# A change to a kernel

A Trainium2 kernel in raw Bass. Each change is traced through the code before it is run; then its result is given, and at the end why.

## The inputs

From the reference program:

~~~python
D_MODEL = 1024
BATCH = 1
SEQ = 512
DEPTH = 2
EPS = 1e-6
NEG_INF = -1e30
FORCE = 1e4
HEAD_DIM = 64
D_MIX = D_MODEL
GDN_HEADS = D_MIX // 4 // HEAD_DIM
GDN_WIDTH = GDN_HEADS * HEAD_DIM
GDN_CONV = 4
GDN_CHUNK = 64
NSA_HEADS = D_MIX // 2 // HEAD_DIM
NSA_WIDTH = NSA_HEADS * HEAD_DIM
NSA_KV_HEADS = 2
NSA_GROUP = NSA_HEADS // NSA_KV_HEADS
NSA_KV_WIDTH = NSA_KV_HEADS * HEAD_DIM
CMP_STRIDE = 16
CMP_LEN = 2 * CMP_STRIDE
SLC_BLOCK = 64
N_SELECT = 16
WINDOW = 512
Q_BLOCK = 128
CONV_WIDTH = D_MIX - GDN_WIDTH - NSA_WIDTH
CONV_GROUPS = 4
CONV_K = 3
ROPE_THETA = 500000.0
ROT_DIM = HEAD_DIM // 4
D_FF = ((8 * D_MODEL + 3 * 256 - 1) // (3 * 256)) * 256
IN_SIZES = (GDN_WIDTH, GDN_WIDTH, GDN_WIDTH, GDN_WIDTH, GDN_HEADS, GDN_HEADS,
            NSA_WIDTH, NSA_KV_WIDTH, NSA_KV_WIDTH, NSA_KV_WIDTH, NSA_KV_WIDTH, NSA_KV_WIDTH, NSA_KV_WIDTH,
            3 * NSA_HEADS, CONV_WIDTH, CONV_WIDTH, CONV_WIDTH)
D_IN = sum(IN_SIZES)
def setup_inputs(seed: int = 0) -> dict:
    key = jax.random.key(seed)
    ks = jax.random.split(key, 20)
    f32 = jnp.float32
    nrm = lambda k, shp, sc: jax.random.normal(k, shp, f32) * sc
    gain = lambda k, shp: 1.0 + 0.02 * jax.random.normal(k, shp, f32)
    dt = jnp.exp(jax.random.uniform(ks[5], (DEPTH, GDN_HEADS), f32) * (jnp.log(0.1) - jnp.log(0.001)) + jnp.log(0.001))
    return {
        "x": nrm(ks[0], (BATCH, SEQ, D_MODEL), 1.0),
        "positions": jnp.tile(jnp.arange(SEQ, dtype=jnp.int32)[None, :], (BATCH, 1)),
        "attn_norm": gain(ks[1], (DEPTH, D_MODEL)),
        "w_in": nrm(ks[2], (DEPTH, D_MODEL, D_IN), D_MODEL ** -0.5),
        "gdn_conv_w": nrm(ks[3], (DEPTH, GDN_CONV, 3 * GDN_WIDTH), GDN_CONV ** -0.5),
        "gdn_a_log": jnp.log(jax.random.uniform(ks[4], (DEPTH, GDN_HEADS), f32, 1.0, 16.0)),
        "gdn_dt_bias": dt + jnp.log(-jnp.expm1(-dt)),
        "gdn_norm": gain(ks[6], (DEPTH, HEAD_DIM)),
        "nsa_q_norm": gain(ks[7], (DEPTH, HEAD_DIM)),
        "nsa_k_norm": gain(ks[8], (DEPTH, 3, HEAD_DIM)),
        "nsa_cmp_pe": nrm(ks[9], (DEPTH, 2, CMP_LEN, HEAD_DIM), 0.1),
        "nsa_cmp_w1": nrm(ks[10], (DEPTH, 2, CMP_LEN * HEAD_DIM, HEAD_DIM), (CMP_LEN * HEAD_DIM) ** -0.5),
        "nsa_cmp_w2": nrm(ks[11], (DEPTH, 2, HEAD_DIM, HEAD_DIM), HEAD_DIM ** -0.5),
        "conv_w": nrm(ks[12], (DEPTH, CONV_K, CONV_WIDTH), CONV_K ** -0.5),
        "w_out": nrm(ks[13], (DEPTH, D_MIX, D_MODEL), D_MIX ** -0.5),
        "ffn_norm": gain(ks[14], (DEPTH, D_MODEL)),
        "w_gate_up": nrm(ks[15], (DEPTH, D_MODEL, 2 * D_FF), D_MODEL ** -0.5),
        "w_down": nrm(ks[16], (DEPTH, D_FF, D_MODEL), D_FF ** -0.5),
    }
def setup_inputs(seed=0):
    import zlib
    import numpy as np
    out = dict(_drawn_inputs(seed))
    spreads = {}
    factors = {'gdn_norm': 6.793, 'nsa_q_norm': 8.0, 'nsa_k_norm': 8.0, 'ffn_norm': 2.808}
    for name, (base, spread) in spreads.items():
        noise = np.random.default_rng([zlib.crc32(name.encode()), seed]).standard_normal(out[name].shape)
        drawn = base * np.exp(spread * noise) if base else spread * noise
        out[name] = __import__('jax').numpy.asarray(drawn.astype(out[name].dtype))
    for name, factor in factors.items():
        out[name] = (out[name] * factor).astype(out[name].dtype)
    return out
~~~

## The kernel

This version passes the check below. Parts that the changes do not touch are left out, as marked.

~~~python
from collections import namedtuple
from contextlib import ExitStack
import numpy as np
import concourse.bass as bass
from concourse import mybir
F32 = mybir.dt.float32
F32R = mybir.dt.float32r
BF16 = mybir.dt.bfloat16
I32 = mybir.dt.int32
ALU = mybir.AluOpType
ACT = mybir.ActivationFunctionType
AX = mybir.AxisListType.X
P = 128
EPS = 1e-6
NEG = -1e30
HEAD = 64
# ... lines 17 to 20 left out
SLOT = 288
# ... lines 22 to 36 left out
    def at(self, name, value, layer):
        return self[name], layer * PER_LAYER.get(name, 0) + value
PER_LAYER = {
    "A": 4, "Dm": 32, "Lmask": 1, "PcT": 2, "TD": 128, "a_hi": 22, "a_lo": 22, "cadd": 4, "cexp": 1,
    "cfac": 1, "cmax": 1, "cmem": 1, "cmp": 3, "cmp_hid": 1, "cmp_kn": 1, "cmp_th": 1, "cmp_u": 1, "cmx": 1,
    "conv": 6, "conv_w": 96, "cprob": 2, "cpt": 2, "cpv": 4, "csc": 2, "cy": 6, "d_in": 64, "d_out": 16, "dabs": 4, "dexp": 4,
    "ev_act": 24, "ev_dve": 10, "exp": 64, "g": 1, "gT": 6, "gback": 6, "gcum": 1, "geg": 1, "geg2": 1, "gexp": 1,
# ... lines 44 to 56 stand in the diff
        self.engine, self.sem, self.n = engine, sem, 0
    def __call__(self, instruction):
        self.n += 1
        instruction.then_inc(self.sem, 1)
        self.engine.wait_ge(self.sem, self.n)
def trunk(nc, A, out):
    T, D = A["x"].shape[1:]
    DEPTH = A["w_in"].shape[0]
    DFF = A["w_down"].shape[1]
    NT, KD = T // P, D // P
    GH, NH, NG = D // 4 // HEAD, D // 2 // HEAD, 2
    GW, NW, KW = GH * HEAD, NH * HEAD, NG * HEAD
    NC = T // CMP_STRIDE - 1
    NW1 = NC + 2
    FT = DFF // P // 2
    assert (T, D, GH, NH) == (512, 1024, 4, 8) and FT * 2 * P == DFF
    o = np.cumsum([0, GW, GW, GW, GW, GH, GH, NW] + [KW] * 6 + [3 * NH, GW, GW, GW]).tolist()
    GQ, GK, GV, GZ, GB, GA, NQ, KC, VC, KS, VS, KWN, VWN, NGT, CB, CC, CX = o[:17]
    CHUNKS = [("gq", GQ, 256, "C"), ("gk", GK, 256, "C"), ("gv", GV, 256, "C"),
              ("zg", GZ, 264, "T"), ("kvs", KS, 256, "T"), ("kvw", KWN, 280, "T"),
# ... lines 77 to 83 stand in the diff
    N_CHUNKS = FFN0 + 2 * PER_HALF
    GROUPS = [(c, g, "dve" if CHUNKS[c][0] in ("gq", "gk", "gv", "cx", "cb") else "act")
              for c in range(N_IN) for g in range(2 if CHUNKS[c][3] == "C" else NT)]
    IN_BANKS = 3
    def in_bank(n):
        return n % IN_BANKS
    def emptied(n):
        e = GROUPS[n][2]
        return e, sum(1 for x in GROUPS[:n + 1] if x[2] == e)
    with ExitStack() as ctx:
        def sb(name, shape, dt=F32):
            return ctx.enter_context(nc.sbuf_tensor(name, shape, dt))
        ctx.enter_context(nc.allow_non_contiguous_dma(reason="small transposed parameter loads"))
        S = Semaphores(nc, ctx)
        ident, tri = sb("ident", [P, P]), sb("tri", [P, P])
# ... lines 99 to 107 left out
        st = sb("st", [P, 9, 32])
        gbuf = sb("gbuf", [P, NT, 8])
        gsc = sb("gsc", [P, 9, NT * GH])
        ngt = sb("ngt", [P, NT, 3 * NH])
        peb = sb("peb", [P, 2])
        vcr = sb("vcr", [P, P])
# ... lines 114 to 129 left out
        whi, wlo = sb("w_hi", [P, 2, KD * SLOT], F32R), sb("w_lo", [P, 2, KD * SLOT], F32R)
# ... lines 131 to 134 left out
        ft = ffn.enter_context(nc.sbuf_tensor("ffn_tmp", [P, 4, T], F32))
# ... lines 136 to 138 left out
        ps = ctx.enter_context(nc.psum_tensor("ps", [P, 8, 512], F32))
        def at(off, *shape):
            v = arena[:, off:off + int(np.prod(shape))]
            if len(shape) == 2:
                return v.rearrange("p (a b) -> p a b", a=shape[0])
            if len(shape) == 3:
                return v.rearrange("p (a b c) -> p a b c", a=shape[0], b=shape[1])
            if len(shape) == 4:
                return v.rearrange("p (a b c d) -> p a b c d", a=shape[0], b=shape[1], c=shape[2])
            return v
        junk = at(19456, D)
        rb = at(15360, T)
# ... lines 151 to 162 left out
        TD, TDT = at(11264, NT * GH, P), at(13312, NT * GH, P)
# ... lines 164 to 182 left out
        vnew = at(3072, GW)
        jq = at(20488, 2, NW)
        rot = at(20488, 3, NT * NH * HALF)
        zt = at(16384, NT, GW)
        nq2 = pbuf[:, 0:NT * NW].rearrange("p (t c) -> p t c", t=NT)
# ... lines 188 to 192 left out
        d_in = nc.dram_tensor("diag_in", [4, 16, 32, 32], F32).ap()
        d_out = nc.dram_tensor("diag_out", [2, 4, 16, 32, 32], F32).ap()
        def slot(buf, c, kt, w):
            return buf[:, c % 2, 0:kt * w].rearrange("p (k n) -> p k n", k=kt)
        def chunk_shape(c):
# ... lines 198 to 204 stand in the diff
            if t:
                act.wait_ge(S["ssq_first"], t)
            nc.scalar.activation(junk, x[:, t, :], ACT.Square, accum_out=st[:, 8, t:t + 1]).then_inc(S["ssq_first"], 1)
        def norm_square_half(act, n, l):
            half, t = divmod(n, NT)
            if n:
                act.wait_ge(*S.at("ssq_next", n, l))
            nc.scalar.activation(junk[:, 0:D // 2], x[:, t, half * D // 2:(half + 1) * D // 2], ACT.Square,
                                 accum_out=st[:, 8, n:n + 1]).then_inc(S["ssq_next"], 1)
        def norm_square_part(act, n, l):
# ... lines 215 to 221 stand in the diff
            V = nc.vector
            chain(V.tensor_scalar(y.bitcast(I32), v.bitcast(I32), -0.5, RSQRT_SEED, ALU.mult, ALU.add))
            for _ in range(3):
                chain(V.tensor_tensor(t, y, y, ALU.mult))
                chain(V.scalar_tensor_tensor(out=t, in0=t, scalar=-0.5, in1=v, op0=ALU.mult, op1=ALU.mult))
                chain(V.scalar_tensor_tensor(out=y, in0=t, scalar=1.5, in1=y, op0=ALU.add, op1=ALU.mult))
        def input_roots(dve, chain, l):
            a, b, y, w = (st[:, 8, 4 * i:4 * i + 4] for i in range(4))
# ... lines 230 to 234 left out
            chain(nc.vector.tensor_scalar(b, a, 1.0 / D, EPS, ALU.mult, ALU.add))
# ... lines 236 to 250 left out
        def load_gains(sp, l):
            p = prm[l]
            sp.dma_start(p.an[:], A["attn_norm"][l].rearrange("(k p) -> p k", p=P)).then_inc(S["norm_gains"], 16)
        def load_params(sp, l):
            p = prm[l]
            sp.dma_start(p.fn[:], A["ffn_norm"][l].rearrange("(k p) -> p k", p=P)).then_inc(S["ffn_gains"], 16)
# ... lines 257 to 270 left out
            for i, (dst, src) in enumerate(params):
                sp.dma_start(dst, src).then_inc(S["conv_w" if i < 6 else "params"], 16)
        def sync_setup(sp):
            sp.dma_start(st[:, 0, 0:NT].bitcast(I32), A["positions"].rearrange("o (t p) -> p (o t)", p=P)
                         ).then_inc(S["pos_in"], 16)
            for t in range(NT):
                if t == NT - 1:
                    load_gains(sp, 0)
                sp.dma_start(x[:, t, :], A["x"][0, t * P:(t + 1) * P, :]).then_inc(S[f"x_in{t}"], 16)
            for c in range(2):
                _, c0, w, _ = CHUNKS[c]
# ... lines 282 to 300 left out
        def vector_setup(dve, chain):
# ... lines 302 to 308 left out
            c1 = 6.28125
# ... lines 310 to 312 left out
            for i, shift in ((0, np.pi / 2), (1, 0.0)):
# ... lines 314 to 317 left out
                for cst in (c1, c2, c3):
# ... lines 319 to 325 left out
                norm_square(act, t)
        def mm_count(c):
            n = 0
            for i in range(c + 1):
# ... lines 330 to 341 stand in the diff
            return v // 2, v % 2, s
        def tiles_of(s):
            return ((0, 1), (2,), (3,))[s]
        def bank_of(k):
# ... lines 346 to 348 left out
        def exps_before(k):
            return 8 * (k // 3) + (0, 4, 6)[k % 3]
        def width(s):
            return 512 if s == 2 else 384
        def prob_of(k, a, i):
            w = width(k % 3)
            c0 = a * w + (P if i == 1 else 0)
            return prob[k % 6][:, c0:c0 + (i + 1) * P]
# ... lines 357 to 362 left out
        HOPS = 5
        def hop_step(s):
            pair, rest = divmod(s, 2 * HOPS)
# ... lines 366 to 378 left out
        def diag_blocks(queue, blocks):
            for b in blocks:
                for s, dst in ((1, TDT), (0, TD)):
                    queue.dma_start(dst[32 * b:32 * b + 32, :, 32 * b:32 * b + 32],
                                    d_out[s, b].rearrange("q i j -> i q j")).then_inc(S["TD"], 16)
        def sync_layer(sp, l):
            for c in range(2, N_CHUNKS):
                sp.wait_ge(*S.at("w_lo", c - 1, l))
                kt, w = chunk_shape(c)
                if c < N_IN:
# ... lines 389 to 403 stand in the diff
                        n0 = (f * FT + i) * P
                        src = A["w_gate_up"][l].rearrange("(k p) n -> p k n", p=P)
                        sp.dma_start(slot(raw, c, kt, w)[:, :, 0:P], src[:, :, n0:n0 + P]).then_inc(S[f"w_in{c % 2}"], 16)
                        src = src[:, :, DFF + n0:DFF + n0 + P]
                        dst = slot(raw, c, kt, w)[:, :, P:2 * P]
                    else:
                        ch, (k0, _) = (i - FT) // 3, DOWN[(i - FT) % 3]
                        r0 = (f * FT + k0) * P
                        src = A["w_down"][l][r0:r0 + kt * P].rearrange("(k p) n -> p k n", p=P)[:, :, ch * 512:ch * 512 + 512]
                        dst = slot(raw, c, kt, w)
                sp.dma_start(dst, src).then_inc(S[f"w_in{c % 2}"], 16)
                if c == 8:
                    sp.wait_ge(*S.at("A", NT, l))
# ... lines 417 to 424 left out
                    for k in range(2):
                        sp.dma_start(w1c[:, k], A["nsa_cmp_w1"][l, k].rearrange("(m p) j -> p m j", p=P)
                                     ).then_inc(S["w1"], 16)
# ... lines 428 to 435 left out
                if c == FFN0 and l + 1 < DEPTH:
                    load_gains(sp, l + 1)
                    load_params(sp, l + 1)
            if l + 1 < DEPTH:
                for c in range(2):
                    sp.wait_ge(*S.at("w_lo", N_CHUNKS - 1 + c, l))
                    _, c0, w, _ = CHUNKS[c]
# ... lines 443 to 452 stand in the diff
                for t in range(NT):
                    pe.wait_ge(S[f"x_in{t}"], 16)
                    for k in range(4):
                        mm = input_block(t, k)
                        if t == NT - 1:
                            mm.then_inc(S["hps0"], 1)
                for k in range(4, KD):
# ... lines 460 to 463 left out
            def tile_transposes(t, m):
                pe.wait_ge(*S.at("x_down", 12 + t + 1, m - 1))
                if t == 0:
                    pe.wait_ge(*S.at("hlo0", 4, m))
                for k in range(4, KD):
                    mm = input_block(t, k)
                    if t == NT - 1:
                        mm.then_inc(S["hps0"], 1)
            def root_rows():
                pe.wait_ge(*S.at("rstd0", 1, l))
# ... lines 474 to 487 stand in the diff
                pe.wait_ge(*S.at("w_hi", 1, l))
                for half in range(2):
                    for g in range(2):
                        if half == 0 and l:
                            pe.wait_ge(*S.at("x_down", 12 + g + 1, l - 1))
                        for ready, part in ((S.at("hhi0", 0, l), 0), (S.at("hlo0", 0, l), 1)):
                            for k in range(4 * half, 4 * half + 4):
                                pe.wait_ge(ready[0], ready[1] + k + 1)
                                nc.tensor.matmul(ps[:, in_bank(g), :], W[0][:, k, g * P:(g + 1) * P], h[part][:, k, :],
                                                 start=part == 0 and k == 0, stop=False)
                        if half == 0 and g == 0 and l:
                            tile_transposes(NT - 1, l)
                pe.wait_ge(*S.at("w_lo", 1, l))
                for g in range(2):
                    three_pass(ps[:, in_bank(g), :], lambda b, k: W[b][:, k, g * P:(g + 1) * P], lambda b, k: h[b][:, k, :],
                               2, range(KD), False, True, S["mm"])
                    if g == 0:
                        root_rows()
            def three_pass(out_ap, a, b, part, kts, first, last, sem=None):
                ab, bb = ((0, 0), (0, 1), (1, 0))[part]
                for i, k in enumerate(kts):
                    mm = nc.tensor.matmul(out_ap, a(ab, k), b(bb, k), start=first and i == 0,
                                          stop=last and i == len(kts) - 1)
                if sem is not None:
                    mm.then_inc(sem, 1)
            def in_group(n, part):
# ... lines 514 to 517 left out
                if part == 0:
                    if g == 0:
                        pe.wait_ge(*S.at("w_lo", c + 1, l))
# ... lines 521 to 523 left out
                W = (slot(whi, c, KD, w), slot(wlo, c, KD, w))
# ... lines 525 to 533 left out
            def cmp_first():
                pe.wait_ge(*S.at("ev_act", 14, l))
                pe.wait_ge(*S.at("w1", 32, l))
                pe.wait_ge(*S.at("A", NT, l))
# ... lines 538 to 545 left out
            def cmp_second():
                pe.wait_ge(*S.at("cmp_hid", 1, l))
                for k in range(2):
                    for g in range(NG):
                        rows = slice(k * HEAD, (k + 1) * HEAD)
# ... lines 551 to 554 left out
            def cmp_third():
                pe.wait_ge(*S.at("cmp_kn", 1, l))
                nc.tensor.transpose(ps[:, 3, 0:NC], kcn[0:NC, 0, :], ident[0:NC, 0:NC]).then_inc(S["cmp"], 1)
# ... lines 558 to 564 left out
            def gdn_back(i, bank):
# ... lines 566 to 572 left out
                for t in range(NT):
                    src = qd[:, t, (i % 2) * P:(i % 2 + 1) * P] if i >= 4 else gtm[:, t, i * P:(i + 1) * P]
                    mm = nc.tensor.transpose(ps[:, bank, t * P:(t + 1) * P], src, ident[:])
                mm.then_inc(S["gback"], 1)
            def gdn_cumsum():
                pe.wait_ge(*S.at("g", 1, l))
                nc.tensor.matmul(ps[:, 7, 0:16], tri[:], gsc[:, 0, :], start=True, stop=True)
                nc.tensor.matmul(ps[:, 7, 16:32], ones[:], gsc[:, 0, :], start=False, stop=True,
                                 skip_group_check=True).then_inc(S["gsum"], 1)
            def gdn_grams(t):
# ... lines 583 to 593 left out
                cols = slice(t * P, (t + 1) * P)
                for par in range(2):
                    rows = slice(par * HEAD, (par + 1) * HEAD)
# ... lines 597 to 599 left out
                for par in range(2):
                    rows = slice(par * HEAD, (par + 1) * HEAD)
# ... lines 602 to 706 left out
            def cmp_scores(half):
                pe.wait_ge(*S.at("qnT", 2 + 2 * half, l))
                pe.wait_ge(*S.at("qlo", 1, l))
                for m in (2 * half, 2 * half + 1):
                    for t in range(NT):
                        c0 = (m % 2 * 4 + t) * 64
# ... lines 713 to 727 left out
            def scores(k):
# ... lines 729 to 743 left out
                for i in tiles_of(s):
                    n, c0 = max(256, (i + 1) * P), 256 if i == 1 else 0
                    for part in range(3):
                        for a in range(2):
                            rows = slice(a * HEAD, (a + 1) * HEAD)
# ... lines 749 to 754 left out
                for i in tiles_of(s):
                    c0 = 256 if i == 1 else 0
                    for a in range(2):
                        if i == 0:
                            mm = nc.tensor.matmul(ps[:, b0 + a, 0:256], identb[:], negm[:], start=False, stop=True,
                                                  skip_group_check=True)
# ... lines 761 to 775 left out
            def pv(v):
# ... lines 777 to 779 left out
                elif br == 0:
                    pe.wait_ge(*S.at("mix_lo", p, l))
                for s in range(3):
# ... lines 783 to 786 left out
                    for i, j, n, b in pieces:
                        for g in range(NG):
                            rows, v0 = slice(g * HEAD, (g + 1) * HEAD), br * 256 + P + g * HEAD
# ... lines 790 to 793 left out
            def cmp_pv(p):
                rows = slice(p // 2 * HEAD, (p // 2 + 1) * HEAD)
                if p == 0:
                    pe.wait_ge(*S.at("PcT", 2, l))
                nc.tensor.matmul(ps[:, 6, :], vcr[rows, :], PcT[rows, p % 2, :],
                                 start=False, stop=True, skip_group_check=True).then_inc(S["cpv"], 1)
            def recur_first(t):
# ... lines 801 to 809 left out
                mm.then_inc(S["wS"], 1)
            def recur_second(t):
                pe.wait_ge(*S.at("vnew", t + 1, l))
                pe.wait_ge(*S.at("qkmask", 1, l))
                for j in range(2):
                    nc.tensor.matmul(ps[:, 7, j * P:(j + 1) * P], kdec[:, t, j * P:(j + 1) * P], vnew[:, j * P:(j + 1) * P],
                                     start=(j == 0), stop=True, skip_group_check=True)
                for j in range(2):
                    nc.tensor.matmul(ps[:, 7, 256 + j * P:256 + (j + 1) * P], qdT[:, j, t * P:(t + 1) * P], state[:, j, :],
                                     start=False, stop=False, skip_group_check=True)
                for h in range(GH):
                    c0 = 256 + h * HEAD
                    mm = nc.tensor.matmul(ps[:, 7, c0:c0 + HEAD], qkT[:, t * GH + h, :], vnew[:, h * HEAD:(h + 1) * HEAD],
                                          start=False, stop=True, skip_group_check=True)
                mm.then_inc(S["oS"], 1)
            def gdn_out(m):
                pe.wait_ge(*S.at("og", NT, l))
                if m == 1:
                    pe.wait_ge(*S.at("mixg_lo", 1, l))
                for t in range(NT):
# ... lines 830 to 856 stand in the diff
            for m in (1, 2):
                query_transposes(m)
            for k in range(N_SLOTS + 4):
                if k < N_SLOTS:
# ... lines 861 to 874 left out
                    recur_first(RECUR_SLOTS.index(k))
                if k - 1 in RECUR_SLOTS:
                    recur_second(RECUR_SLOTS.index(k - 1))
                if k == N_SLOTS + 3:
# ... lines 879 to 917 stand in the diff
                    c, cnt = FFN0 + f * PER_HALF + i, f * FT + i
                    if cnt == 0:
                        ffn_first()
                        continue
                    pe.wait_ge(*S.at("w_lo", c + 1, l))
                    W = (slot(whi, c, KD, 256), slot(wlo, c, KD, 256))
                    h = (hhi, hlo)
                    for s in range(2):
                        if i >= 2:
                            pe.wait_ge(*S.at("up_mul" if s else "gsc", cnt - 1, l))
# ... lines 928 to 934 stand in the diff
                    for q, (k0, kn) in enumerate(DOWN):
                        c = FFN0 + f * PER_HALF + FT + ch * 3 + q
                        pe.wait_ge(*S.at("w_lo", c + 1, l))
                        if ch == 0:
                            pe.wait_ge(*S.at("a_lo", f * FT + k0 + kn, l))
                        W = (slot(whi, c, kn, 512), slot(wlo, c, kn, 512))
                        a = (ahi, alo)
                        for t in range(NT):
                            if q == 0 and f == 0 and ch == 0 and t == 0:
                                pe.wait_ge(*S.at("rb", 1, l))
                            if q == 0 and f == 1 and ch == 0:
                                pe.wait_ge(*S.at("x_down", t + 1, l))
                            for part in range(3):
                                three_pass(ps[:, (4 if ch == 0 else 0) + t, :],
                                           lambda b, k: a[b][:, k0 + k, t * P:(t + 1) * P], lambda b, k: W[b][:, k, :],
                                           part, range(kn), q == 0 and part == 0, q == 2 and part == 2,
                                           S["mm"] if part == 2 else None)
                            if l + 1 < DEPTH and f == 1 and ch == 1:
                                if q == 0 and t == 0:
                                    pe.wait_ge(*S.at("x_down", 12, l))
# ... lines 955 to 960 left out
        def scalar_layer(act, l):
            def split_hi(c, l=l):
                if c >= N_CHUNKS:
                    c, l = c - N_CHUNKS, l + 1
                if l == DEPTH:
                    return
                if c < 2:
                    act.wait_ge(S[f"prefetched{c}"], 16 * (l + 1))
                    if l:
                        act.wait_ge(*S.at("mm", mm_count(N_CHUNKS - 2 + c), l - 1))
                else:
                    act.wait_ge(*S.at(f"w_in{c % 2}", 16 * loads(c), l))
                    act.wait_ge(*S.at("mm", mm_count(c - 2), l))
                kt, w = chunk_shape(c)
                nc.scalar.activation(whi[:, c % 2, 0:kt * w], raw[:, c % 2, 0:kt * w], ACT.Copy).then_inc(S["w_hi"], 1)
            def raw_hi(c):
                act.wait_ge(*S.at("ffn_gains", 16, l))
                for k in (2 * c, 2 * c + 1):
                    act.wait_ge(*S.at("hps1", k + 1, l))
                    nc.scalar.activation(hhi[:, k, :], ps[:, k % 4, :], ACT.Copy, scale=prm[l].fn[:, k:k + 1]
                                         ).then_inc(S["hhi1"], 1)
            def ev(dst, src, scale=1.0):
                return nc.scalar.activation(dst, src, ACT.Copy, scale=scale)
            def empty_group(n):
# ... lines 985 to 989 left out
                if name == "cmp":
                    if g == 0:
                        act.wait_ge(*S.at("vbs", 1, l))
# ... lines 993 to 996 left out
                    for gg in range(2):
                        rows = slice(gg * HEAD, (gg + 1) * HEAD)
# ... lines 999 to 1057 left out
            for n in range(len(GROUPS)):
                c, g, e = GROUPS[n]
                last = n + 1 == len(GROUPS) or GROUPS[n + 1][0] != c
# ... lines 1061 to 1143 left out
                if n == 25:
                    act.wait_ge(*S.at("cmp", 2, l))
                    for b in range(4):
                        cols = slice(b % 2 * HEAD, (b % 2 + 1) * HEAD)
                        i = ev(vcr[32 * b:32 * b + NC, cols], ps[0:NC, 7, cols])
                    i.then_inc(S["vcr"], 1)
# ... lines 1150 to 1162 left out
            for br in range(2):
                act.wait_ge(*S.at("kps", br + 1, l))
                ev(hlo[:, br, :], ps[:, K_BANKS[br], :]).then_inc(S["khi"], 1)
            def unroped_T(m):
                act.wait_ge(*S.at("qnps", m + 1, l))
                ev(qnT[:, m, :], ps[:, QN_BANKS[m], :]).then_inc(S["qnT"], 1)
            def query_hi(m):
                act.wait_ge(*S.at("qps", m + 1, l))
                ev(hhi[:, m, :], ps[:, Q_BANKS[m], :]).then_inc(S["qhi"], 1)
            def exp(k, a):
                s = k % 3
                if a == 0:
                    act.wait_ge(*S.at("nmax", k + 1, l))
                    if k >= 6:
                        act.wait_ge(*S.at("ptr", 2 * (k - 5), l))
                for i in tiles_of(s):
                    col = att_at(k) + (2 * a + i if s == 0 else a)
                    c0 = 256 if i == 1 else 0
                    nc.scalar.activation(prob_of(k, a, i), ps[:, bank_of(k) + a, c0:c0 + (i + 1) * P], ACT.Exp,
                                         bias=att[:, 0, col:col + 1], accum_out=att[:, 1, col:col + 1]).then_inc(S["exp"], 1)
            def evacuate(k):
# ... lines 1184 to 1186 left out
                ev(pT_of(k, 1), ps[:, 5, 0:width(k % 3)]).then_inc(S["pTa"], 1)
            def mix_hi(p):
                act.wait_ge(*S.at("cpv", p + 1, l))
                ev(ahi[:, 2 + p, :], ps[:, 6, :]).then_inc(S["mix_hi"], 1)
# ... lines 1191 to 1197 left out
            for k in range(N_SLOTS + LAG_TRANSPOSE):
# ... lines 1199 to 1208 left out
                if k == N_SLOTS + 1:
                    act.wait_ge(*S.at("pv", 7, l))
                    split_hi(13)
# ... lines 1212 to 1214 left out
                if k in CMP_SLOTS:
                    par = CMP_SLOTS.index(k)
                    act.wait_ge(*S.at("cpt", par + 1, l))
                    ev(PcT[:, par, :], ps[:, 7, :]).then_inc(S["PcT"], 1)
# ... lines 1219 to 1221 left out
                if k in (OG_SLOT + 2, OG_SLOT + 3):
                    m = k - OG_SLOT - 2
                    ev(ahi[:, 6 + m, :], ccb[:, m, :]).then_inc(S["mixc_hi"], 1)
                if k in OUT_SLOTS:
                    m = OUT_SLOTS.index(k)
                    act.wait_ge(*S.at("ogT", m + 1, l))
# ... lines 1228 to 1248 stand in the diff
                    split_hi(c + 2)
                    act.wait_ge(*S.at("gsc", cnt + 1, l))
                    nc.scalar.activation(ft[:, cnt % 2, :], ft[:, cnt % 2, :], ACT.Silu).then_inc(S["silu"], 1)
                    act.wait_ge(*S.at("up_mul", cnt + 1, l))
                    ev(ahi[:, i, :], ft[:, 2 + cnt % 2, :]).then_inc(S["a_hi"], 1)
                for i in range(FT, PER_HALF):
                    c = FFN0 + f * PER_HALF + i
                    if c + 2 <= N_CHUNKS:
                        split_hi(c + 2)
                    if l + 1 < DEPTH and f == 1 and i == FT + 3:
# ... lines 1259 to 1262 left out
            if l + 1 < DEPTH:
                for t in range(NT):
                    act.wait_ge(*S.at("x_down", 12 + t + 1, l))
                    if t < NT - 1:
                        norm_square_half(act, NT + t, l)
        def pool_layer(pool, chain, l):
            def split_lo_quarter(c, i):
                if i == 0:
                    pool.wait_ge(*S.at("w_hi", c + 1, l))
# ... lines 1272 to 1275 left out
                if i == 3:
                    ins.then_inc(S["w_lo"], 1)
            def split_lo(c, l=l):
# ... lines 1279 to 1282 left out
                pool.wait_ge(*S.at("w_hi", c + 1, l))
                kt, w = chunk_shape(c)
                nc.gpsimd.tensor_tensor(wlo[:, c % 2, 0:kt * w], raw[:, c % 2, 0:kt * w],
                                        whi[:, c % 2, 0:kt * w].bitcast(F32), ALU.subtract).then_inc(S["w_lo"], 1)
# ... lines 1287 to 1309 left out
            scaled(qd, gtm[:, :, 0:GW], 3).then_inc(S["qdec"], 1)
            scaled(kbe, gtm[:, :, GW:2 * GW], 4)
            scaled(kdec, gtm[:, :, GW:2 * GW], 5)
            scaled(vb, gtm[:, :, 2 * GW:3 * GW], 1).then_inc(S["vbs"], 1)
# ... lines 1314 to 1326 left out
            pool.wait_ge(*S.at("zth", 1, l))
# ... lines 1328 to 1385 left out
        def vector_layer(dve, chain, l):
# ... lines 1387 to 1389 left out
            def raw_lo(c):
                for k in (2 * c, 2 * c + 1):
                    dve.wait_ge(*S.at("hhi1", k + 1, l))
                    V.scalar_tensor_tensor(out=hlo[:, k, :], in0=ps[:, k % 4, :], scalar=prm[l].fn[:, k:k + 1],
                                           in1=hhi[:, k, :].bitcast(F32), op0=ALU.mult, op1=ALU.subtract
                                           ).then_inc(S["hlo1"], 1)
# ... lines 1396 to 1431 left out
            def cmp_norm(piece):
# ... lines 1433 to 1444 left out
                if piece == 2:
                    newton()
                    newton()
                    for g in range(NG):
                        cols = slice(g * HEAD, (g + 1) * HEAD)
# ... lines 1450 to 1455 left out
            def cmp_keys():
                dve.wait_ge(*S.at("cmp", 3, l))
                for g in range(NG):
                    rows = slice(g * HEAD, (g + 1) * HEAD)
# ... lines 1460 to 1486 left out
            def gate_sums():
# ... lines 1488 to 1493 left out
                for par in range(2):
                    rows = slice(par * HEAD, (par + 1) * HEAD)
# ... lines 1496 to 1529 left out
            def diag_merge():
# ... lines 1531 to 1549 left out
                for s in range(2):
                    for half in range(2):
                        src, c = t3[half * HEAD:(half + 1) * HEAD], slice(8 * half, 8 * half + 8)
# ... lines 1553 to 1601 left out
            def hop_dve(s):
# ... lines 1603 to 1609 left out
                else:
                    dst, inv = {1: (cYT, TD), 2: (cY2, TD), 3: (cYT, TDT)}[i]
# ... lines 1612 to 1737 left out
                V.tensor_reduce(att[:, 0, col:col + n], v, AX, ALU.max, negate=True).then_inc(S["nmax"], 1)
# ... lines 1739 to 1747 left out
            def mix_lo(p):
                dve.wait_ge(*S.at("mix_hi", p + 1, l))
                lo_part(alo[:, MIX_LO[2 + p], :], ps[:, 6, :], ahi[:, 2 + p, :], S["mix_lo"])
            def recurrence(t, part):
                if part == 0:
                    dve.wait_ge(*S.at("wS", t + 1, l))
                    V.tensor_tensor(vnew, vb[:, t, :], ps[:, 7, 0:GW], ALU.subtract).then_inc(S["vnew"], 1)
# ... lines 1755 to 1782 left out
            def lo_part(dst, full, hi, done):
                V.tensor_tensor(dst, full, hi.bitcast(F32), ALU.subtract).then_inc(done, 1)
# ... lines 1785 to 1788 left out
            for k in range(N_SLOTS + LAG_TRANSPOSE):
# ... lines 1790 to 1815 left out
                if k in (OG_SLOT + 6, OG_SLOT + 7):
                    m = k - OG_SLOT - 6
                    dve.wait_ge(*S.at("mixc_hi", m + 1, l))
                    lo_part(alo[:, MIX_LO[6 + m], :], ccb[:, m, :], ahi[:, 6 + m, :], S["mixc_lo"])
                if k in OUT_SLOTS:
                    m = OUT_SLOTS.index(k)
# ... lines 1822 to 1837 stand in the diff
                    c, cnt = FFN0 + f * PER_HALF + i, f * FT + i
# ... lines 1839 to 1850 stand in the diff
                for ch in range(2):
                    c = FFN0 + f * PER_HALF + FT + ch * 3 + 2
                    for t in range(NT):
                        dve.wait_ge(*S.at("mm", mm_count(c - 1) + t + 1, l))
                        xs = x[:, t, ch * 512:(ch + 1) * 512]
                        V.scalar_tensor_tensor(out=xs, in0=ps[:, (4 if ch == 0 else 0) + t, :], scalar=st[:, 8, 24 + t:25 + t],
                                               in1=xs, op0=ALU.mult, op1=ALU.add).then_inc(S["x_down"], 1)
                    if l + 1 < DEPTH and f == 1 and ch == 0:
                        dve.wait_ge(*S.at("norm_gains", 16, l + 1))
                        input_lo(dve, range(4), l + 1)
        with nc.Block() as block:
            @block.sync
            def _(sp):
                sync_setup(sp)
                for l in range(DEPTH):
# ... lines 1866 to 1905 left out
~~~

## The check

Each version is built for the chip and then run in the instruction-level simulator with its race detector on. The run must end, and the outputs must be finite and agree with the reference within bounds. A version can fail by a data race, a semaphore race, a deadlock, NaN or inf, wrong values, a read of memory that it has not written, or a refusal by the build. The simulator fills memory that was never written with NaN and refuses most reads of bytes that still belong to an earlier tile. The race detector takes semaphore waits and drains, with what follows from them, as order. Queue order serves between TensorE's matmuls and transposes, except in the row-tile case below; on another engine it does not order a compute instruction's write after an earlier compute instruction's read, whatever the distance. It also counts as data races, when nothing orders them, two engines on one PSUM bank and 32-partition quadrant, reads included; two matmuls from different row tiles of one tiling mode into one bank and quadrant; and two Pool instructions in which different Q7 cores both read or both write the same 16 partitions, the cores being counted from each operand's start partition. A wait on an engine's compute instruction covers its earlier compute instructions. Most reads of SBUF or PSUM bytes last written under another tensor's name are refused, padding included.

## Change 1, to the kernel above

~~~diff
--- before.py
+++ after.py
@@ -44,13 +44,13 @@
     "gexp1": 1, "gln": 1, "gr": 4, "gram": 4, "gsq": 1, "gsum": 1, "gtm": 6, "gtr": 6, "gy": 1, "gsc": 22, "hhi0": 8, "hhi1": 8,
     "hlo0": 8, "hlo1": 8, "hop": 20, "hop_act": 8, "hop_dve": 16, "hps0": 8,
     "hps1": 8, "inverse": 24, "kcT": 1, "kgain": 2, "khi": 2, "klo": 2, "kn": 1, "kps": 2, "kred": 2, "ksq": 2, "mix_hi": 4,
-    "mix_lo": 4, "mixc_hi": 2, "mixc_lo": 2, "mixg_hi": 2, "mixg_lo": 2, "mm": 142, "ngth": 1, "nmax": 24, "nq2": 4,
+    "mix_lo": 4, "mixc_hi": 2, "mixc_lo": 2, "mixg_hi": 2, "mixg_lo": 2, "mm": 136, "ngth": 1, "nmax": 24, "nq2": 4,
     "norm_gains": 16, "ffn_gains": 16, "oS": 4, "rb": 1, "rbps": 1, "rstd0": 1, "rstd1": 1, "rbt": 1, "rbtps": 1, "rb2": 1, "unscaled": 2, "oall": 1, "og": 4, "ogT": 2, "ored": 1, "oroot": 1, "osq": 1, "pTa": 24, "pTd": 24,
     "params": 160, "pscaled": 48, "ptr": 48, "pv": 8, "qdec": 1, "qhi": 4, "qkmask": 1, "qkn": 1, "qlo": 4, "qn": 4,
     "qnT": 4, "qnps": 4, "qps": 4, "qred": 4, "qrms": 1, "qseed": 1, "qsq": 4, "roped": 1, "scan": 1, "score": 24,
     "silu": 22, "ssq1": 8, "ssq_next": 8, "state": 4, "szero": 1, "tdzero": 1, "img_act": 2, "img_dve": 4, "imgzero": 1, "solved": 1, "vprod": 1, "up_mul": 22,
     "vbs": 1, "vcr": 1, "vnew": 4, "w1": 32, "wS": 4, "w_hi": 50, "w_in0": 656, "w_in1": 656, "w_lo": 50, "x_down": 16,
-    "x_res": 16, "zgate": 1, "zth": 1,
+    "x_res": 8, "zgate": 1, "zth": 1,
 }
 class Chain:
     def __init__(self, engine, sem):
@@ -77,7 +77,9 @@
               ("cmp", KC, 256, "C"), ("cc", CC, 256, "C"), ("nq0", NQ, 256, "T"), ("nq1", NQ + 256, 256, "T"),
               ("cx", CX, 256, "C"), ("cb", CB, 256, "C")]
     N_IN = len(CHUNKS)
-    N_OUT = D // 256
+    N_OUT = 2 * (D // 512)
+    OUT_KS = ((2, 3, 6, 7), (0, 1, 4, 5))
+    OUT_BANKS = ((2, 3, 0, 1), (4, 5, 6, 7))
     DOWN = [(0, 4), (4, 4), (8, FT - 8)]
     PER_HALF = FT + 2 * len(DOWN)
     FFN0 = N_IN + N_OUT
@@ -198,7 +200,7 @@
             if c < N_IN:
                 return KD, CHUNKS[c][2]
             if c < FFN0:
-                return KD, 256
+                return KD // 2, 512
             i = (c - FFN0) % PER_HALF
             return (KD, 256) if i < FT else (DOWN[(i - FT) % 3][1], 512)
         def norm_square(act, t):
@@ -215,7 +217,7 @@
             part, t = divmod(n, NT)
             if n:
                 act.wait_ge(*S.at("ssq1", n, l))
-            c0, c1 = ((0, 768), (768, D))[part]
+            c0, c1 = ((0, D // 2), (D // 2, D))[part]
             nc.scalar.activation(junk[:, 0:c1 - c0], x[:, t, c0:c1], ACT.Square,
                                  accum_out=st[:, 8, 16 + n:17 + n]).then_inc(S["ssq1"], 1)
         def rsqrt(chain, y, v, t):
@@ -330,12 +332,14 @@
                 if i < N_IN:
                     n += 2 if CHUNKS[i][3] == "C" else NT
                 elif i < FFN0:
-                    n += NT
+                    n += NT if (i - N_IN) % 2 else 1
                 else:
                     n += 2 if (i - FFN0) % PER_HALF < FT else NT
             return n
+        def ffn_bank(cnt, s):
+            return (2 * (cnt % FT % 2) if cnt else 4) + s
         def loads(c):
-            return sum(4 if N_IN <= i < FFN0 else 2 if i >= FFN0 and (i - FFN0) % PER_HALF < FT else 1
+            return sum(3 if N_IN <= i < FFN0 else 2 if i >= FFN0 and (i - FFN0) % PER_HALF < FT else 1
                        for i in range(2 + c % 2, c + 1, 2))
         def slot_of(k):
             v, s = divmod(k, 3)
@@ -389,15 +393,17 @@
                     src = A["w_in"][l].rearrange("(k p) n -> p k n", p=P)[:, :, CHUNKS[c][1]:CHUNKS[c][1] + w]
                     dst = slot(raw, c, kt, w)
                 elif c < FFN0:
-                    n0 = (c - N_IN) * 256
+                    pair, half = divmod(c - N_IN, 2)
+                    cols = slice(pair * 512, (pair + 1) * 512)
                     dst = slot(raw, c, kt, w)
-                    src = A["w_out"][l].rearrange("(k p) n -> p k n", p=P)[:, :, n0:n0 + 256]
-                    sp.dma_start(dst[:, 0:2, :], src[:, 0:2, :]).then_inc(S[f"w_in{c % 2}"], 16)
+                    nsa, plain = ((0, 2), (2, 0))[half]
                     for g in range(NG):
-                        rows = A["w_out"][l][GW + g * NW // 2:GW + (g + 1) * NW // 2, n0:n0 + 256]
-                        sp.dma_start(dst[g * HEAD:(g + 1) * HEAD, 2:6, :], rows.rearrange("(m d) n -> d m n", d=HEAD)
+                        r0 = GW + g * NW // 2 + half * 2 * HEAD
+                        rows = A["w_out"][l][r0:r0 + 2 * HEAD, cols]
+                        sp.dma_start(dst[g * HEAD:(g + 1) * HEAD, nsa:nsa + 2, :], rows.rearrange("(m d) n -> d m n", d=HEAD)
                                      ).then_inc(S[f"w_in{c % 2}"], 16)
-                    src, dst = src[:, 6:8, :], dst[:, 6:8, :]
+                    src = A["w_out"][l].rearrange("(k p) n -> p k n", p=P)[:, (6, 0)[half]:(8, 2)[half], cols]
+                    dst = dst[:, plain:plain + 2, :]
                 else:
                     f, i = divmod(c - FFN0, PER_HALF)
                     if i < FT:
@@ -443,10 +449,12 @@
                     sp.dma_start(slot(raw, c, KD, w),
                                  A["w_in"][l + 1].rearrange("(k p) n -> p k n", p=P)[:, :, c0:c0 + w]).then_inc(S[f"prefetched{c}"], 16)
         def sync_finish(sp):
-            for t in range(NT):
-                sp.wait_ge(*S.at("x_down", 12 + t + 1, DEPTH - 1))
-                sp.dma_start(out[0, t * P:(t + 1) * P, :], x[:, t, :]).then_inc(S["stored"], 16)
-            sp.wait_ge(S["stored"], 16 * NT)
+            for half in range(2):
+                cols = slice(half * D // 2, (half + 1) * D // 2)
+                for t in range(NT):
+                    sp.wait_ge(*S.at("x_down", 8 + 4 * half + t + 1, DEPTH - 1))
+                    sp.dma_start(out[0, t * P:(t + 1) * P, cols], x[:, t, cols]).then_inc(S["stored"], 16)
+            sp.wait_ge(S["stored"], 32 * NT)
         def tensor_layer(pe, l):
             def first_transposes():
                 pe.wait_ge(S["consts"], 1)
@@ -474,14 +482,22 @@
                 for t in range(NT):
                     mm = nc.tensor.transpose(ps[:, 6, t * P:(t + 1) * P], st[:, 8, 8 + t:9 + t].broadcast_to([P, P]), ident[:])
                 mm.then_inc(S["rbtps"], 1)
-            def raw_transposes(c):
-                pe.wait_ge(*S.at("x_res", 4 * (c + 1), l))
-                if c >= 2:
-                    pe.wait_ge(*S.at("hlo1", 2 * (c - 1), l))
-                for k in (2 * c, 2 * c + 1):
+            def raw_block(t, k):
+                return nc.tensor.transpose(ps[:, k % 4, t * P:(t + 1) * P], x[:, t, k * P:(k + 1) * P], ident[:])
+            def raw_first_half():
+                pe.wait_ge(*S.at("x_res", NT, l))
+                for k in range(KD // 2):
                     for t in range(NT):
-                        mm = nc.tensor.transpose(ps[:, k % 4, t * P:(t + 1) * P], x[:, t, k * P:(k + 1) * P], ident[:])
+                        mm = raw_block(t, k)
                     mm.then_inc(S["hps1"], 1)
+            def raw_tile(t):
+                pe.wait_ge(*S.at("x_res", NT + t + 1, l))
+                if t == 0:
+                    pe.wait_ge(*S.at("hlo1", KD // 2, l))
+                for k in range(KD // 2, KD):
+                    mm = raw_block(t, k)
+                    if t == NT - 1:
+                        mm.then_inc(S["hps1"], 1)
             def first_groups():
                 w = CHUNKS[0][2]
                 W, h = (slot(whi, 0, KD, w), slot(wlo, 0, KD, w)), (hhi, hlo)
@@ -830,27 +846,27 @@
                     mm = nc.tensor.transpose(ps[:, 7, t * P:(t + 1) * P], og[:, t, m * P:(m + 1) * P], ident[:])
                 mm.then_inc(S["ogT"], 1)
             mix = (lambda k: ahi[:, k, :], lambda k: alo[:, MIX_LO[k], :])
-            def out_first(t, kts, first):
-                c = N_IN
-                W = (slot(whi, c, KD, 256), slot(wlo, c, KD, 256))
-                o = ps[:, 2 + t // 2, t % 2 * 256:t % 2 * 256 + 256]
+            def out_part(pair, half, t, js, first, last):
+                c = N_IN + 2 * pair + half
+                W = (slot(whi, c, KD // 2, 512), slot(wlo, c, KD // 2, 512))
                 for part in range(3):
                     ab, bb = ((0, 0), (0, 1), (1, 0))[part]
-                    for i, k in enumerate(kts):
-                        if first and t == 0 and part == 0 and k == 0:
-                            pe.wait_ge(*S.at("mixg_lo", 2, l))
-                        mm = nc.tensor.matmul(o, mix[ab](k)[:, t * P:(t + 1) * P], W[bb][:, k, :],
-                                              start=first and t % 2 == 0 and part == 0 and i == 0, stop=not first and part == 2,
-                                              skip_group_check=True)
-                if not first:
-                    mm.then_inc(S["mm"], 1)
+                    for j in js:
+                        mm = nc.tensor.matmul(ps[:, OUT_BANKS[pair][t], :], mix[ab](OUT_KS[half][j])[:, t * P:(t + 1) * P],
+                                              W[bb][:, j, :], start=first and part == 0 and j == js[0],
+                                              stop=last and part == 2 and j == js[-1], skip_group_check=True)
+                return mm
             def out_filler(t):
                 if t == 0:
                     pe.wait_ge(*S.at("w_lo", N_IN + 1, l))
                     pe.wait_ge(*S.at("mixc_lo", 2, l))
-                    pe.wait_ge(*S.at("mix_lo", 3, l))
+                    pe.wait_ge(*S.at("mix_lo", 2, l))
                     pe.wait_ge(*S.at("exp", exps_before(23), l))
-                out_first(t, [6, 7, 2, 3, 4, 0, 1], True)
+                if t == 2:
+                    pe.wait_ge(*S.at("exp", exps_before(24), l))
+                mm = out_part(0, 0, t, range(4), True, False)
+                if t == NT - 1:
+                    mm.then_inc(S["mm"], 1)
             query_transposes(0)
             for t in range(NT):
                 unroped_transposes(t)
@@ -879,39 +895,44 @@
                     cmp_pv(NH // 2 - 1)
                 if k >= N_SLOTS:
                     out_filler(k - N_SLOTS)
-            pe.wait_ge(*S.at("mix_lo", 4, l))
+            pe.wait_ge(*S.at("w_lo", N_IN + 2, l))
+            pe.wait_ge(*S.at("mixg_lo", 2, l))
+            pe.wait_ge(*S.at("mix_lo", 3, l))
             for t in range(NT):
-                out_first(t, [5], False)
-            for c in range(N_IN + 1, FFN0):
-                pe.wait_ge(*S.at("w_lo", c + 1, l))
-                W = (slot(whi, c, KD, 256), slot(wlo, c, KD, 256))
-                for t in range(NT):
-                    if c > N_IN + 1:
-                        pe.wait_ge(*S.at("x_res", 4 * (c - N_IN - 1) + t + 1, l))
-                    for part in range(3):
-                        three_pass(ps[:, 4 + t, 0:256], lambda b, k: mix[b](k)[:, t * P:(t + 1) * P], lambda b, k: W[b][:, k, :],
-                                   part, range(KD), part == 0, part == 2, S["mm"] if part == 2 else None)
-                    if t == 0:
-                        raw_transposes(c - N_IN - 1)
+                out_part(0, 1, t, range(3), False, False)
+                if t == 0:
+                    pe.wait_ge(*S.at("mix_lo", 4, l))
+                out_part(0, 1, t, range(3, 4), False, True).then_inc(S["mm"], 1)
+            pe.wait_ge(*S.at("w_lo", N_IN + 3, l))
+            for t in range(NT):
+                mm = out_part(1, 0, t, range(4), True, False)
+                if t == 0:
+                    raw_first_half()
+            mm.then_inc(S["mm"], 1)
+            pe.wait_ge(*S.at("w_lo", N_IN + 4, l))
+            for t in range(NT):
+                out_part(1, 1, t, range(4), False, True).then_inc(S["mm"], 1)
+                if t:
+                    raw_tile(t - 1)
             def ffn_first():
                 pe.wait_ge(*S.at("w_lo", FFN0 + 1, l))
                 W = (slot(whi, FFN0, KD, 256), slot(wlo, FFN0, KD, 256))
                 h = (hhi, hlo)
-                pe.wait_ge(*S.at("hlo1", 6, l))
+                pe.wait_ge(*S.at("hlo1", KD // 2, l))
                 for s in range(2):
                     for part in range(3):
-                        three_pass(ps[:, s, :], lambda b, k: W[b][:, k, s * P:(s + 1) * P], lambda b, k: h[b][:, k, :],
-                                   part, range(6), part == 0, False)
-                    if s == 0:
-                        raw_transposes(3)
-                pe.wait_ge(*S.at("hlo1", 8, l))
+                        three_pass(ps[:, ffn_bank(0, s), :], lambda b, k: W[b][:, k, s * P:(s + 1) * P], lambda b, k: h[b][:, k, :],
+                                   part, range(KD // 2), part == 0, False)
+                        if s == 0 and part == 1:
+                            raw_tile(NT - 1)
+                pe.wait_ge(*S.at("hlo1", KD, l))
                 for s in range(2):
                     for part in range(3):
-                        three_pass(ps[:, s, :], lambda b, k: W[b][:, k, s * P:(s + 1) * P], lambda b, k: h[b][:, k, :],
-                                   part, range(6, KD), False, part == 2, S["mm"] if part == 2 else None)
+                        three_pass(ps[:, ffn_bank(0, s), :], lambda b, k: W[b][:, k, s * P:(s + 1) * P], lambda b, k: h[b][:, k, :],
+                                   part, range(KD // 2, KD), False, part == 2, S["mm"] if part == 2 else None)
                 pe.wait_ge(*S.at("rstd1", 1, l))
                 for t in range(NT):
-                    mm = nc.tensor.transpose(ps[:, 4, t * P:(t + 1) * P], st[:, 8, 24 + t:25 + t].broadcast_to([P, P]), ident[:])
+                    mm = nc.tensor.transpose(ps[:, 6, t * P:(t + 1) * P], st[:, 8, 24 + t:25 + t].broadcast_to([P, P]), ident[:])
                 mm.then_inc(S["rbps"], 1)
             for f in range(2):
                 for i in range(FT):
@@ -928,7 +949,7 @@
                         elif f == 1:
                             pe.wait_ge(*S.at("x_down", 4 + 2 * i + s + 1, l))
                         for part in range(3):
-                            three_pass(ps[:, 2 * (i % 2) + s, :], lambda b, k: W[b][:, k, s * P:(s + 1) * P],
+                            three_pass(ps[:, ffn_bank(cnt, s), :], lambda b, k: W[b][:, k, s * P:(s + 1) * P],
                                        lambda b, k: h[b][:, k, :], part, range(KD), part == 0, part == 2,
                                        S["mm"] if part == 2 else None)
                 for ch in range(2):
@@ -1228,21 +1249,21 @@
                     ev(ahi[:, m, :], ps[:, 7, :]).then_inc(S["mixg_hi"], 1)
             mix_hi(NH // 2 - 1)
             split_hi(N_IN + 2)
+            split_hi(N_IN + 3)
             raw_hi(0)
-            split_hi(N_IN + 3)
             raw_hi(1)
-            split_hi(FFN0)
-            raw_hi(2)
-            act.wait_ge(*S.at("x_res", 12, l))
             for t in range(NT):
                 norm_square_part(act, t, l)
+            split_hi(FFN0)
             for t in range(NT):
-                act.wait_ge(*S.at("x_res", 12 + t + 1, l))
+                if t == NT - 1:
+                    split_hi(FFN0 + 1)
+                    raw_hi(2)
+                    raw_hi(3)
+                act.wait_ge(*S.at("x_res", NT + t + 1, l))
                 norm_square_part(act, NT + t, l)
-            split_hi(FFN0 + 1)
-            raw_hi(3)
             act.wait_ge(*S.at("rbps", 1, l))
-            ev(rb, ps[:, 4, :]).then_inc(S["rb"], 1)
+            ev(rb, ps[:, 6, :]).then_inc(S["rb"], 1)
             for f in range(2):
                 for i in range(FT):
                     c, cnt = FFN0 + f * PER_HALF + i, f * FT + i
@@ -1822,16 +1843,14 @@
                     dve.wait_ge(*S.at("mixg_hi", m + 1, l))
                     lo_part(alo[:, MIX_LO[m], :], ps[:, 7, :], ahi[:, m, :], S["mixg_lo"])
             mix_lo(NH // 2 - 1)
-            for c in range(N_OUT):
+            for pair in range(2):
                 for t in range(NT):
-                    dve.wait_ge(*S.at("mm", mm_count(N_IN + c - 1) + (t + 1 if c else t // 2 * 2 + 2), l))
-                    xs = x[:, t, c * 256:(c + 1) * 256]
-                    o = ps[:, 4 + t, 0:256] if c else ps[:, 2 + t // 2, t % 2 * 256:t % 2 * 256 + 256]
-                    V.tensor_tensor(xs, o, xs, ALU.add).then_inc(S["x_res"], 1)
-                    if c and t == 1:
-                        raw_lo(c - 1)
+                    dve.wait_ge(*S.at("mm", mm_count(N_IN + 2 * pair) + t + 1, l))
+                    xs = x[:, t, pair * 512:(pair + 1) * 512]
+                    V.tensor_tensor(xs, ps[:, OUT_BANKS[pair][t], :], xs, ALU.add).then_inc(S["x_res"], 1)
+                raw_lo(2 * pair)
+                raw_lo(2 * pair + 1)
             token_roots()
-            raw_lo(3)
             dve.wait_ge(*S.at("rb", 1, l))
             for f in range(2):
                 for i in range(FT):
@@ -1839,12 +1858,12 @@
                     dve.wait_ge(*S.at("mm", mm_count(c) - 1, l))
                     if cnt >= 2:
                         dve.wait_ge(*S.at("up_mul", cnt - 1, l))
-                    V.tensor_tensor(ft[:, cnt % 2, :], ps[:, 2 * (i % 2), :], rb, ALU.mult).then_inc(S["gsc"], 1)
+                    V.tensor_tensor(ft[:, cnt % 2, :], ps[:, ffn_bank(cnt, 0), :], rb, ALU.mult).then_inc(S["gsc"], 1)
                     dve.wait_ge(*S.at("silu", cnt + 1, l))
                     dve.wait_ge(*S.at("mm", mm_count(c), l))
                     if cnt >= 2:
                         dve.wait_ge(*S.at("a_lo", cnt - 1, l))
-                    V.tensor_tensor(ft[:, 2 + cnt % 2, :], ps[:, 2 * (i % 2) + 1, :], ft[:, cnt % 2, :], ALU.mult
+                    V.tensor_tensor(ft[:, 2 + cnt % 2, :], ps[:, ffn_bank(cnt, 1), :], ft[:, cnt % 2, :], ALU.mult
                                     ).then_inc(S["up_mul"], 1)
                     dve.wait_ge(*S.at("a_hi", cnt + 1, l))
                     lo_part(alo[:, i, :], ft[:, 2 + cnt % 2, :], ahi[:, i, :], S["a_lo"])
~~~

### Trace

1. The hunks in order.
 - `PER_LAYER`: `mm` 142 to 136, `x_res` 16 to 8; `w_in0` and `w_in1` stay at 656.
 - Constants: `N_OUT = 2 * (D // 512)`, `OUT_KS`, `OUT_BANKS`.
 - `chunk_shape`: w_out chunks become 4 k-tiles by 512.
 - `norm_square_part`: column split 512/512.
 - `mm_count`, new `ffn_bank`, and `loads` (4 to 3 for a w_out chunk).
 - `sync_layer`: w_out DMAs into `raw`, counted on `w_in{c % 2}`.
 - `sync_finish`: half-row stores.
 - `raw_transposes` becomes `raw_first_half` and `raw_tile` (banks 0-3, `hps1`).
 - `out_part`, `out_filler` and the output loop (OUT_BANKS).
 - `ffn_first`: banks 4, 5 and 6.
 - Scalar order, vector residual loop, FFN bank reads.

2. Constants. D_FF = (8959 // 768) * 256 = 2816, so FT = 11 and PER_HALF = 17. There are 12 input chunks and N_OUT = 4, so FFN0 = 16 and N_CHUNKS = 50, unchanged. A w_out chunk takes 4 * 512 = 2048 columns of a slot of 8 * 288 = 2304, so it fits.

3. Does `mm` agree with 136? The old w_out chunks gave 4 * 4 = 16. Now a first half gives 1 (`if t == NT - 1: mm.then_inc(S["mm"], 1)` or the increment after the loop) and a second half gives 4, so two pairs give 10. 142 - 16 + 10 = 136, and `mm_count` uses `NT if (i - N_IN) % 2 else 1`. `x_res` is 2 * 4 = 8. Both agree.

4. Do the w_out rows match the mix tiles? For half 0, `nsa, plain = (0, 2)`: slots 0-1 take heads m = 0, 1 of each group (r0 = GW + g*256), and slots 2-3 take k-tiles 6:8. OUT_KS[0] = (2, 3, 6, 7) matches. For half 1, slots 0-1 take tiles 0:2 and slots 2-3 take heads at r0 + 128, against (0, 1, 4, 5). The layout is consistent.

5. How many increments does a w_out chunk now put on `w_in{c % 2}`? The `for g in range(NG)` loop issues two, and the common `sp.dma_start(dst, src).then_inc(S[f"w_in{c % 2}"], 16)` issues one: three DMAs, 48. `loads` says 3, so the waits inside a layer agree. The old code issued four.

6. Does the per-layer total agree with 656? Even chunks from c = 2: five input chunks (2, 4, 6, 8, 10) give 5. Chunks 12 and 14 gave 8 before and give 6 now. FFN gate/up chunks 16 to 26 give 6 * 2 = 12, down chunks 28, 30, 32 give 3, gate/up 34 to 42 give 10, down 44, 46, 48 give 3. Old total: 41 * 16 = 656. New total: 39 * 16 = 624. Odd chunks: 5 + 8 + 10 + 3 + 12 + 3 = 41 before and 39 now, also 624. Chunks 0 and 1 are counted on `prefetched{c}` by the printed layer-end loads and waits, so they do not fill the gap. The table keeps 656 for both.

7. What does this do to layer 1? `at` returns `layer * PER_LAYER.get(name, 0) + value`. For chunk 2, `split_hi` waits `S.at("w_in0", 16 * loads(2), 1)`, which is 656 + 16 = 672. Layer 0 leaves `w_in0` at 624. In layer 1 the sync queue loads chunk 2 after `w_lo` reaches 51, which gives 640, and chunk 3 after 52. Chunk 4 needs `sp.wait_ge(*S.at("w_lo", c - 1, l))`, that is `w_lo` >= 53, the split of chunk 2. Pool's split waits `w_hi` >= 53, which is the very `split_hi(2)` held at 672. No later even load can be issued, so 640 is final. Scalar waits on sync, sync on Pool, Pool on Scalar. The cycle closes whatever the schedule, because layer 1 exists (DEPTH = 2).

8. Does layer 0 fail before that? With l = 0 the offset vanishes, so `w_in` waits are exact. Output banks: `out_filler` at t = 0 takes bank 2 after `exps_before(23)` = 62 and at t = 2 takes bank 0 after `exps_before(24)` = 64, all exponentials. `bank_of` is left out, so the mapping of slots to banks 0-3 is not shown. Operands: `mix_lo` 2 covers tiles 2 and 3, `mixc_lo` 2 covers 6 and 7; in half 1, `mixg_lo` 2, `mix_lo` 3 and then 4 cover 0, 1, 4, 5.

9. Pair 1 writes banks 4-7. Banks 6 and 7 were read by the mix copies, covered by `mix_lo` 4 and `mixg_lo` 2. Banks 4 and 5 are freed through the pT evacuations that `pv` consumes; those wait lines are left out. `raw_first_half` rewrites banks 0-3 after `x_res` 4, the last pair-0 read. `raw_tile(0)` waits `hlo1` 4 before rewriting them with k = 4-7.

10. FFN start: banks 4 and 5 are reused in `ffn_first`. `raw_tile(2)` earlier waited `x_res` 7, which covers the reads of banks 4-6, so bank 6 for `rbps` closes too. For cnt 1, `ffn_bank` gives 2 and 3, after `hlo1` 8 in `ffn_first`. For cnt 2, banks 0 and 1 come under the same wait.

11. Does the new scalar order lock in layer 0? `split_hi(15)` needs `mm_count(13)`, produced by pair 0 without chunk 15. `split_hi(16)` follows pair 1's first half. At t = 3, `split_hi(17)` needs chunk 15's four groups, which need only `w_lo` 16. `raw_hi(2)` needs `raw_tile(3)`, issued in `ffn_first` after chunk 16 and `x_res` 8. Nothing circular appears.

12. Weighing: layer 0 shows no printed fault. The stale 656 leaves the first weight wait of layer 1 on `w_in0` 32 short with its only supplier blocked behind it, certain on every schedule. The forecast is a deadlock early in layer 1, at chunk 2.

Verdict before the run: it deadlocks (chance of passing: 3 in 100).

### Result

The version deadlocked.

~~~text
DeadlockException: Deadlock detected!
simulate(): machine quiescent with 21 timeline(s) still parked — deadlock:
  core 0 I-10311: parked on SemWait { wait: SyncWait { sync_type: semaphore, id: 129, ant_name: Some("w_hi"), wait_mode: sem_ge_imm, wait_value: Some(53), wait_reg: None }, receive_overhead_ns: 35 }
  core 0 I-11767: parked on SemWait { wait: SyncWait { sync_type: semaphore, id: 134, ant_name: Some("conv"), wait_mode: sem_ge_imm, wait_value: Some(8), wait_reg: None }, receive_overhead_ns: 7 }
  core 0 I-252: parked on SemWait { wait: SyncWait { sync_type: semaphore, id: 111, ant_name: Some("w_lo"), wait_mode: sem_ge_imm, wait_value: Some(53), wait_reg: None }, receive_overhead_ns: 0 }
[cut]
~~~

## Trying a fix

Steps 6 and 7 found it: the parked waits for `w_hi` 53 and `w_lo` 53 are the two links behind layer 1's chunk 2. The message is cut before any `w_in0` line. Both `w_in0` and `w_in1` must become 624.

~~~diff
--- before.py
+++ after.py
@@ -50,5 +50,5 @@
     "qnT": 4, "qnps": 4, "qps": 4, "qred": 4, "qrms": 1, "qseed": 1, "qsq": 4, "roped": 1, "scan": 1, "score": 24,
     "silu": 22, "ssq1": 8, "ssq_next": 8, "state": 4, "szero": 1, "tdzero": 1, "img_act": 2, "img_dve": 4, "imgzero": 1, "solved": 1, "vprod": 1, "up_mul": 22,
-    "vbs": 1, "vcr": 1, "vnew": 4, "w1": 32, "wS": 4, "w_hi": 50, "w_in0": 656, "w_in1": 656, "w_lo": 50, "x_down": 16,
+    "vbs": 1, "vcr": 1, "vnew": 4, "w1": 32, "wS": 4, "w_hi": 50, "w_in0": 624, "w_in1": 624, "w_lo": 50, "x_down": 16,
     "x_res": 8, "zgate": 1, "zth": 1,
 }
~~~

With 624 as the layer offset, chunk 2 of layer 1 waits for 624 + 16 = 640, which its own load supplies, and chunk 3 does the same on `w_in1`. The waits of layer 0 do not change. The remaining risk is a race that the deadlock hid, in the new bank order or in left-out waits; `mm` at 136 and `x_res` at 8 recount correctly, so a pass is likely. Chance of passing: 88 in 100.

The patched version passed the check.

The run confirms that with 624 in both entries the two layers finish with correct values; the patched version was not run on a chip. The patch cures the fault: it adds no wait, gives up no overlap and keeps the three-DMA chunks. Another place is the chunk itself: a fourth DMA and 4 in `loads` would fit 656, at the price of part of the change. No run tested a single hunk alone.

## Why change 1 failed

`at` adds `layer * PER_LAYER.get(name, 0)` to each wait value, so an entry must equal what one whole layer really adds to its semaphore; `loads` keeps only the running count inside a layer. Before the change the four DMAs of a w_out chunk made both totals exactly right. A chip would hang too: the awaited count is never reached, and the Trainium skill's page on debugging hangs lists unsatisfiable semaphore waits as a cause.

The trace in hindsight. The forecast of a deadlock was right, and by the real cause. Steps 5 to 7 decided it and hold.

One sentence of step 11 is too strong: chunk 15's four groups do not need only `w_lo` 16. In the TensorE queue its third and fourth groups follow `raw_tile(0)` and `raw_tile(1)`, which wait `x_res` 5 and 6, and `raw_tile(0)` also waits `hlo1` 4. Those come from `raw_hi(0)` and `raw_hi(1)`, which precede `split_hi(17)` in the Scalar queue, and from the Vector work that follows them, so the conclusion that nothing is circular stands.

Steps 8 and 9 rested on left-out lines for `bank_of` and the pT evacuation waits. The pass of the patched version, which differs in the two constants alone, shows no failure from these bank reuses in the simulator, nor from the layer-0 order of step 11. The trace named no second fault, and the run showed none.

To carry over. When a change alters how many increments a layer gives a semaphore, for example by the number of DMAs in a chunk, recount the semaphore's per-layer total as well as the running count inside the layer, and test the first wait of the second layer with the new offset.
